# A change to a kernel

A Trainium2 kernel in Tile for eight cores. Each change is traced through the code before it is run; then its result is given, and at the end why.

## The inputs

From the reference program:

~~~python
D_MODEL = 1024
BATCH = 1
SEQ = 512
DEPTH = 1
MEM_LEN = 256
N_BRANCH = 3
CONV_WIDTH = D_MODEL // 2
CONV_TAPS = 3
SSM_WIDTH = D_MODEL // 2
SSM_GROUP = 16
SSM_GROUPS = SSM_WIDTH // SSM_GROUP
SSM_STATE = 64
XATTN_HEADS = 4
XATTN_HEAD_DIM = 128
XATTN_WIDTH = XATTN_HEADS * XATTN_HEAD_DIM
D_FF = 4 * D_MODEL
GATE_COLS = N_BRANCH * D_MODEL
IN_COLS = GATE_COLS + 3 * CONV_WIDTH + SSM_WIDTH + XATTN_WIDTH
ALPHA = (2.0 * DEPTH) ** 0.25
BETA = (8.0 * DEPTH) ** -0.25
LN_EPS = 1e-5
DT_MIN = 1e-3
DT_MAX = 1e-1
kernel_name = "hybrid_gated_conv_s5_xattn_deepnorm"
~~~

The reference program's inputs, by name, type and shape, before any split over the cores:

~~~text
x: bfloat16 [1, 512, 1024]
mem: bfloat16 [1, 256, 1024]
w_in: bfloat16 [1, 1024, 5632]
b_gate: bfloat16 [1, 3072]
conv_w: bfloat16 [1, 3, 512]
w_conv_out: bfloat16 [1, 512, 1024]
ssm_lam_re: bfloat16 [1, 32, 64]
ssm_lam_im: bfloat16 [1, 32, 64]
ssm_log_dt: bfloat16 [1, 32]
ssm_b_re: bfloat16 [1, 32, 64, 16]
ssm_b_im: bfloat16 [1, 32, 64, 16]
ssm_c_re: bfloat16 [1, 32, 16, 64]
ssm_c_im: bfloat16 [1, 32, 16, 64]
ssm_d: bfloat16 [1, 512]
w_glu: bfloat16 [1, 512, 2048]
w_kv: bfloat16 [1, 1024, 1024]
w_xattn_out: bfloat16 [1, 512, 1024]
w_out: bfloat16 [1, 1024, 1024]
ln1_g: bfloat16 [1, 1024]
ln1_b: bfloat16 [1, 1024]
w_up: bfloat16 [1, 1024, 4096]
b_up: bfloat16 [1, 4096]
w_down: bfloat16 [1, 4096, 1024]
b_down: bfloat16 [1, 1024]
ln2_g: bfloat16 [1, 1024]
ln2_b: bfloat16 [1, 1024]
~~~

## The kernel

This version passes the check below. Parts that the changes do not touch are left out, as marked.

~~~python
import math
import ml_dtypes
import numpy as np
import concourse.bass as bass
from concourse import mybir
from concourse.masks import make_identity
AX = ("core_a", "core_b", "hbm")
BF = mybir.dt.bfloat16
F32 = mybir.dt.float32
ALU = mybir.AluOpType
ACT = mybir.ActivationFunctionType
ALPHA = 2.0 ** 0.25
EPS = 1e-5
# ... lines 14 to 36 left out
def kernel(tc, ins, outs):
    nc = tc.nc
    V, S, PE, G, SP = nc.vector, nc.scalar, nc.tensor, nc.gpsimd, nc.sync
    out = outs[0]
    w_in = ins["w_in"][0]
    GROUPS = [list(range(8))]
    pid = SP.partition_id()
    vpid = V.partition_id()
    with tc.sbuf_pool(name="sb", bufs=1) as sb, tc.sbuf_pool(name="wk", bufs=2) as wk, tc.psum_pool(
        name="ps", bufs=1
    ) as ps:
        n_id = [0]
        def T(shape, dt=BF, name=None, tag=None, bufs=1):
            n_id[0] += 1
            nm = name or f"t{n_id[0]}"
            return sb.tile(shape, dt, name=nm, tag=tag or nm, bufs=bufs)
        def mm_ps(shape, dt=F32, tag="mm", bufs=4):
            n_id[0] += 1
            return ps.tile(shape, dt, name=f"p{n_id[0]}", tag=tag, bufs=bufs)
        x_sb = [T([128, 1024], name=f"x{t}", tag="xp", bufs=4) for t in range(4)]
        lamdt = T([128, 2, 2], name="lamdt")
        for t in range(4):
            SP.dma_start(out=x_sb[t][:], in_=ins["x"][0, t * 128 : (t + 1) * 128, :])
        ldt = T([128, 2, 2], name="ldt")
        S.dma_start(out=ldt[:].rearrange("p a g -> p (a g)"), in_=ins["ssm_log_dt"][0].partition_broadcast(128))
        for i, nm in ((1, "ssm_lam_im"), (0, "ssm_lam_re")):
            S.dma_start(out=lamdt[:, i, :], in_=ins[nm][0].rearrange("(a g) p -> (g p) a", a=2))
        ident = T([128, 128], name="ident")
        make_identity(nc, ident[:])
        NN = 5 + NC_
        nvals_i = T([128, NN], mybir.dt.int32, name="nvals_i")
        G.iota(nvals_i[:, 0:5], [[1, 5]], base=0, channel_multiplier=0)
        G.iota(nvals_i[:, 5:NN], [[L, NC_]], base=L, channel_multiplier=0)
        bri = T([128, 2, 2, 16], name="bri")
        for ri, nm in enumerate(("ssm_b_re", "ssm_b_im")):
            G.dma_start(out=bri[:, ri], in_=ins[nm][0].rearrange("(a g) p h -> (g p) a h", a=2))
        cn = T([32, 2, 2, 64], name="cn")
        for ri, nm in enumerate(("ssm_c_re", "ssm_c_im")):
            for a in range(2):
                G.dma_start(
                    out=cn[16 * a : 16 * a + 16, ri, :, :],
                    in_=ins[nm][0, 2 * a : 2 * a + 2, :, :].rearrange("g h p -> h g p"),
                )
# ... lines 80 to 86 stand in the diff
                out=wAB[:, :, s, :],
                in_=w_in[:, bass.ds(pid * 64 + 3072 + 512 * s, 64)].rearrange("(j p) c -> p j c", j=8),
            )
        head = pid // 2
        mem2 = T([128, 2, 1024], name="mem2")
        SP.dma_start(out=mem2[:], in_=ins["mem"][0].rearrange("(t p) c -> p t c", t=2))
        mem_sb = [mem2[:, t, :] for t in range(2)]
        wkv = T([128, 8, 2, 128], name="wkv")
        for s in range(2):
            SP.dma_start(
                out=wkv[:, :, s, :],
                in_=ins["w_kv"][0, :, bass.ds(head * 128 + 512 * s, 128)].rearrange("(j p) c -> p j c", j=8),
            )
        wq = T([128, 8, 128], name="wq")
        SP.dma_start(out=wq[:], in_=w_in[:, bass.ds(head * 128 + 5120, 128)].rearrange("(j p) c -> p j c", j=8))
        SP.dma_start(
# ... lines 103 to 111 stand in the diff
                out=wg[:, :, s, :],
                in_=w_in[:, bass.ds(pid * 128 + 1024 * s, 128)].rearrange("(j p) c -> p j c", j=8),
            )
        wco = T([128, 4, 128], name="wco")
        SP.dma_start(out=wco[:], in_=ins["w_conv_out"][0].rearrange("(p j) c -> p j c", j=4))
        wxo = T([128, 4, 128], name="wxo")
        SP.dma_start(out=wxo[:], in_=ins["w_xattn_out"][0].rearrange("(j p) c -> p j c", j=4))
        wgl = T([128, 4, 2, 128], name="wgl")
        for s in range(2):
            SP.dma_start(
# ... lines 122 to 129 stand in the diff
                out=wout[:, j : j + 2, :],
                in_=ins["w_out"][0, j * 128 : (j + 2) * 128, :].rearrange("(j p) c -> p j c", j=2),
            )
        wup = T([128, 8, 512], name="wup")
        for j in range(0, 8, 4):
            SP.dma_start(
                out=wup[:, j : j + 4, :],
                in_=ins["w_up"][0, j * 128 : (j + 4) * 128, :].rearrange("(j p) c -> p j c", j=4),
            )
        wdn = T([128, 4, 1024], name="wdn", tag="wA")
        for j in range(0, 4, 2):
            SP.dma_start(
                out=wdn[:, j : j + 2, :],
                in_=ins["w_down"][0, j * 128 : (j + 2) * 128, :].rearrange("(j p) c -> p j c", j=2),
# ... lines 144 to 165 stand in the diff
        V.tensor_copy(nvals[:], nvals_i[:])
        xT = T([128, 8, 512], name="xT")
        wsp = T([128, 512], name="wsp")
        V.memset(wsp[:], 0.0)
        pwarm = mm_ps([128, 512])
        def warm(n):
            for _ in range(n):
                PE.matmul(pwarm[:], lhsT=wsp[:, 0:128], rhs=wsp[:], start=True, stop=True)
        def make_xT(t):
            px = mm_ps([128, 8, 128], BF, tag="tp", bufs=2)
            for j in range(8):
                PE.transpose(px[:, j, :], x_sb[t][:, j * 128 : (j + 1) * 128], ident[:])
            V.tensor_copy(xT[:, 0:4, t * 128 : (t + 1) * 128], px[:, 0:4, :])
            S.copy(xT[:, 4:8, t * 128 : (t + 1) * 128], px[:, 4:8, :])
# ... lines 180 to 187 left out
        for g2 in range(2):
            S.activation(out=dtv[64 * g2 : 64 * g2 + 64], in_=ldt[64 * g2 : 64 * g2 + 64, :, g2], func=ACT.Exp)
        den = T([128, 2], F32, name="den")
        t2 = T([128, 2], F32, name="t2")
        V.tensor_tensor(out=den[:], in0=lr, in1=lr, op=ALU.mult)
        V.tensor_tensor(out=t2[:], in0=li, in1=li, op=ALU.mult)
        V.tensor_tensor(out=den[:], in0=den[:], in1=t2[:], op=ALU.add)
        V.reciprocal(den[:], den[:])
        th = T([128, 2], F32, name="th")
        V.tensor_tensor(out=th[:], in0=li, in1=dtv[:], op=ALU.mult)
        ld = T([128, 2], F32, name="ld")
        V.tensor_tensor(out=ld[:], in0=lr, in1=dtv[:], op=ALU.mult)
        kk = T([128, 2], F32, name="kk")
        V.tensor_scalar(out=kk[:], in0=th[:], scalar1=1.0 / TWO_PI, scalar2=MAGIC, op0=ALU.mult, op1=ALU.add)
# ... lines 202 to 208 left out
        V.tensor_scalar(out=kk[:], in0=kk[:], scalar1=-MAGIC, scalar2=None, op0=ALU.add)
        tnh = T([128, 2], F32, name="tnh")
        S.activation(out=tnh[:], in_=ld[:], func=ACT.Tanh, scale=0.5)
        mg = T([128, 5, 2], F32, name="mg")
        S.activation(out=mg[:], in_=lj[:], func=ACT.Exp)
        tr = T([128, 2], F32, name="tr")
        V.scalar_tensor_tensor(out=tr[:], in0=kk[:], scalar=-C1, in1=th[:], op0=ALU.mult, op1=ALU.add)
        V.scalar_tensor_tensor(out=tr[:], in0=kk[:], scalar=-C2, in1=tr[:], op0=ALU.mult, op1=ALU.add)
        V.tensor_scalar(out=tr[:], in0=tr[:], scalar1=1.0 / TWO_PI, scalar2=None, op0=ALU.mult)
        SC = 6.2831845
        def angles(E, lo, hi, nm, extra):
            n = hi - lo
            ang = T([128, 2, n + extra], F32, name=nm + "ang")
            rnd = T([128, 2, n], F32, name=nm + "rnd")
            for a in range(2):
                E.tensor_scalar(out=ang[:, a, 0:n], in0=nvals[:, lo:hi], scalar1=tr[:, a : a + 1], scalar2=None, op0=ALU.mult)
            E.tensor_scalar(out=rnd[:], in0=ang[:, :, 0:n], scalar1=MAGIC, scalar2=None, op0=ALU.add)
            E.tensor_scalar(out=rnd[:], in0=rnd[:], scalar1=-MAGIC, scalar2=None, op0=ALU.add)
            E.tensor_tensor(out=ang[:, :, 0:n], in0=ang[:, :, 0:n], in1=rnd[:], op=ALU.subtract)
# ... lines 228 to 230 left out
            sn = T([128, 2, n + extra], F32, name=nm + "sn")
            cs = T([128, 2, n], F32, name=nm + "cs")
            return ang, rnd, sn, cs
        a5, r5, sn, cs = angles(V, 0, 5, "s5", 1)
        aN, rN, sN, cN = angles(G, 5, NN, "sN", 0)
# ... lines 236 to 238 left out
        for (o, i_) in ((sn, a5), (sN, aN)):
            S.activation(out=o[:], in_=i_[:], func=ACT.Sin, scale=SC)
            if o is sn:
                S.activation(out=cs[:], in_=r5[:], func=ACT.Sin, scale=-SC, bias=half_pi[:, 0:1])
            else:
                S.activation(out=cN[:], in_=rN[:], func=ACT.Sin, scale=-SC, bias=half_pi[:, 0:1])
        cwd = T([64, 4], F32, name="cwd")
        V.tensor_copy(cwd[:], cwb[:])
        cct = T([128, 2, 2, 16], F32, name="cct")
        pcc = mm_ps([128, 2, 32], BF, tag="tp", bufs=2)
        for ri in range(2):
            PE.transpose(pcc[:, ri, :], cn[:, ri, :, :].rearrange("q g p -> q (g p)"), ident[0:32, 0:32])
        V.tensor_copy(cct[:, 0].rearrange("p a h -> p (a h)"), pcc[:, 0, :])
        V.tensor_scalar(out=cct[:, 1].rearrange("p a h -> p (a h)"), in0=pcc[:, 1, :], scalar1=-1.0, scalar2=None, op0=ALU.mult)
        convT = T([64, 512], name="convT")
# ... lines 254 to 271 stand in the diff
            pA = mm_ps([128, 512])
            pB = mm_ps([128, 512])
            for s, p in ((2, pB), (0, pA)):
                for j in range(8):
                    PE.matmul(
                        p[:],
                        lhsT=wAB[:, j, s : s + 2, :].rearrange("p a b -> p (a b)"),
                        rhs=xT[:, j, :],
# ... lines 280 to 282 left out
            ch_sb = T([64, 512], F32, name="ch_sb", tag="f512", bufs=3)
            uT = T([64, 512], name="uT")
            cb_sb = T([64, 512], F32, name="cb_sb", tag="f512", bufs=3)
            S.copy(uT[:], pB[64:128, :])
            S.copy(ch_sb[:], pB[0:64, :])
            S.copy(cb_sb[:], pA[0:64, :])
            sm2 = [128, 2, 2]
            em1 = T([128, 2], F32, name="em1")
            V.tensor_scalar(out=em1[:], in0=tnh[:], scalar1=-1.0, scalar2=1.0, op0=ALU.mult, op1=ALU.add)
            V.reciprocal(em1[:], em1[:])
# ... lines 293 to 301 left out
            V.scalar_tensor_tensor(out=nri[:, 0, :], in0=t2_[:], scalar=-2.0, in1=nri[:, 0, :], op0=ALU.mult, op1=ALU.add)
# ... lines 303 to 318 left out
            def powers(E, n, src, pad, op_r, op_i, nm):
                sh = [128, n, 2, 16]
                pq = [[T(sh, F32, name=f"{nm}{i}{w}") for w in range(2)] for i in range(2)]
                for w in range(2):
                    for i, pw in ((0, ar), (1, ai)):
                        E.tensor_tensor(
                            out=pq[i][w][:],
                            in0=src[:, w].unsqueeze(1).to_broadcast(sh),
                            in1=pw[:, 0:n, :].unsqueeze(3).to_broadcast(sh),
                            op=ALU.mult,
                        )
                for ri, op in ((0, op_r), (1, op_i)):
                    for g2 in range(2):
                        pr = slice(64 * g2, 64 * g2 + 64)
                        o = pad[pr].rearrange("p j (a x) -> p j a x", a=2)[:, :, :, 64 * ri + 16 * g2 : 64 * ri + 16 * g2 + 16]
                        E.tensor_tensor(out=o, in0=pq[0][ri][pr], in1=pq[1][1 - ri][pr], op=op)
            powers(G, 5, cct, cpad, ALU.add, ALU.subtract, "cp")
            powers(V, 4, bb, bpad, ALU.subtract, ALU.add, "bp")
            def blk(pad, j, a, ri):
                o = 128 * a + 64 * ri
                return pad[:, j, o : o + 64]
# ... lines 340 to 343 left out
            for k in range(3):
                G.tensor_scalar(out=dgw[:, k, :], in0=ident[0:64, 0:64], scalar1=cwd[:, k : k + 1], scalar2=None, op0=ALU.mult)
            pcv = mm_ps([64, 512])
            for k in range(3):
                PE.matmul(pcv[:], lhsT=dgw[:, k, :], rhs=pp[:, k : k + 512], start=k == 0, stop=k == 2)
            V.tensor_tensor(out=convT[:], in0=pcv[:], in1=cb_sb[:], op=ALU.mult)
            PAT = dict(repeat="R (i j) f -> S (R i) j f", sizes=dict(j=4))
            send(0, conv_all[:], convT[:], **PAT)
            mT = T([128, 8, 256], name="mT")
            for t in range(2):
                px = mm_ps([128, 8, 128], BF, tag="tp", bufs=2)
                for j in range(8):
# ... lines 356 to 382 stand in the diff
                S.copy(hi[:], p[:, 0:256])
                V.tensor_tensor(out=lo[:], in0=p[:, 0:256], in1=hi[:], op=ALU.subtract)
                return hi, lo
            pk_ = mm_ps([128, 512])
# ... lines 387 to 404 stand in the diff
                for ri in range(2):
                    for tau in range(L):
                        PE.matmul(
                            pinj[:, a, ri, :],
                            lhsT=w1[:, L - 1 - tau, a, ri, :],
                            rhs=uv[:, tau, :],
# ... lines 411 to 415 left out
            ma, mb, mc, md = (T(shm, F32, name=f"mod{i}") for i in range(4))
            V.tensor_tensor(out=ma[:], in0=pinj[:, :, 0, :], in1=ct, op=ALU.mult)
            V.tensor_tensor(out=mb[:], in0=pinj[:, :, 1, :], in1=st_, op=ALU.mult)
            V.tensor_tensor(out=ma[:], in0=ma[:], in1=mb[:], op=ALU.add)
            V.tensor_tensor(out=mc[:], in0=pinj[:, :, 1, :], in1=ct, op=ALU.mult)
            V.tensor_tensor(out=md[:], in0=pinj[:, :, 0, :], in1=st_, op=ALU.mult)
            V.tensor_tensor(out=mc[:], in0=mc[:], in1=md[:], op=ALU.subtract)
            gr = T(shm, F32, name="gr")
            gi = T(shm, F32, name="gi")
            for a in range(2):
                rho = mg[:, 4, a : a + 1].to_broadcast([128, NC_])
                V.tensor_tensor_scan(out=gr[:, a, :], data0=rho, data1=ma[:, a, :], initial=0.0, op0=ALU.mult, op1=ALU.add)
                V.tensor_tensor_scan(out=gi[:, a, :], data0=rho, data1=mc[:, a, :], initial=0.0, op0=ALU.mult, op1=ALU.add)
            stt = T([128, 2, 2, NC_ + 1], name="stt")
            V.memset(stt[:, :, :, 0:1], 0.0)
            V.tensor_tensor(out=ma[:], in0=gr[:], in1=ct, op=ALU.mult)
            V.tensor_tensor(out=mb[:], in0=gi[:], in1=st_, op=ALU.mult)
            V.tensor_tensor(out=stt[:, :, 0, 1 : NC_ + 1], in0=ma[:], in1=mb[:], op=ALU.subtract)
# ... lines 434 to 478 stand in the diff
                psc = mm_ps([128, 512])
                sl = slice(t * 128, (t + 1) * 128)
                PE.matmul(psc[:, 0:256], lhsT=qh[:, sl], rhs=kh[:], start=True, stop=False)
                PE.matmul(psc[:, 0:256], lhsT=qh[:, sl], rhs=kl[:], start=False, stop=False)
                PE.matmul(psc[:, 0:256], lhsT=ql[:, sl], rhs=kh[:], start=False, stop=True)
                mx = T([128, 1], F32, name=f"mx{t}")
                V.tensor_reduce(out=mx[:], in_=psc[:, 0:256], axis=mybir.AxisListType.X, op=ALU.max)
                V.tensor_scalar(out=mx[:], in0=mx[:], scalar1=-scale, scalar2=None, op0=ALU.mult)
                pe_ = T([128, 256], F32, name=f"pe{t}")
                rs = T([128, 1], F32, name=f"rs{t}")
                S.activation(out=pe_[:], in_=psc[:, 0:256], func=ACT.Exp, scale=scale, bias=mx[:, 0:1], accum_out=rs[:])
                V.reciprocal(rs[:], rs[:])
# ... lines 491 to 503 stand in the diff
                    PE.transpose(ppt[:, m, t, :], pns[t][:, m * 128 : (m + 1) * 128], ident[:])
            pT = T([128, 2, 256], name="pT")
            V.tensor_copy(pT[:], ppt[:].rearrange("p m t s -> p m (t s)"))
            po = mm_ps([128, 512])
            for m in range(2):
# ... lines 509 to 518 stand in the diff
                    PE.matmul(pys[:, tau, :], lhsT=kin[:, tau - s, :], rhs=uv[:, s, :], start=s == 0, stop=False)
                for n, (a, ri) in enumerate(((0, 0), (0, 1), (1, 0), (1, 1))):
                    PE.matmul(
                        pys[:, tau, :], lhsT=blk(cpad, tau + 1, a, ri), rhs=stt[:, a, ri, 0:NC_], start=False, stop=n == 3
                    )
            S.activation(
# ... lines 525 to 530 stand in the diff
            m0 = T([128, 512], F32, name="m0", tag="f512", bufs=3)
            V.scalar_tensor_tensor(out=m0[:], in0=tg[:, 0, :], scalar=1.0, in1=pya[:], op0=ALU.add, op1=ALU.mult)
            pyc = mm_ps([128, 512])
            for j in range(4):
                PE.matmul(
                    pyc[:], lhsT=wxo[:, j, :], rhs=o_all[:, 2 * j : 2 * j + 2, :].rearrange("p a f -> p (a f)"), start=j == 0, stop=j == 3
                )
            m2 = T([128, 512], F32, name="m2", tag="f512", bufs=3)
            V.scalar_tensor_tensor(out=m2[:], in0=tg[:, 2, :], scalar=1.0, in1=pyc[:], op0=ALU.add, op1=ALU.mult)
            V.tensor_tensor(out=m0[:], in0=m0[:], in1=m2[:], op=ALU.add)
            pgb = mm_ps([128, 512])
            for j in range(4):
                PE.matmul(pgb[:], lhsT=wgl[:, j, 1, :], rhs=ys_all[:, j, :], start=j == 0, stop=j == 3)
            tb = T([128, 512], F32, name="tb", tag="f512", bufs=3)
            S.activation(out=tb[:], in_=pgb[:], func=ACT.Tanh, scale=0.5)
            V.scalar_tensor_tensor(out=tb[:], in0=tb[:], scalar=1.0, in1=g1[:], op0=ALU.add, op1=ALU.mult)
            pga = mm_ps([128, 512])
            for j in range(4):
                PE.matmul(pga[:], lhsT=wgl[:, j, 0, :], rhs=ys_all[:, j, :], start=j == 0, stop=j == 3)
# ... lines 550 to 620 stand in the diff
            for hf in range(2):
# ... lines 622 to 634 stand in the diff
                S.activation(
# ... lines 636 to 645 stand in the diff
                        PE.matmul(
                            pd[h][:], lhsT=hdn[:, f, 128 * i : 128 * i + 128], rhs=wdn[:, f, h * 512 : (h + 1) * 512], start=f == 0, stop=f == 3
                        )
# ... lines 649 to 671 stand in the diff
~~~

## The check

Each version is built for the chip and then run in the instruction-level simulator with its race detector on. The run must end, and the outputs must be finite and agree with the reference within bounds. A version can fail by a data race, a semaphore race, a deadlock, NaN or inf, wrong values, a read of memory that it has not written, or a refusal by the build. The simulator fills memory that was never written with NaN and refuses most reads of bytes that still belong to an earlier tile. Tile gives a tile its slot at its first write; tiles of one tag take their slots in the order in which the code first writes them, while other ready work may be reordered; a deadlock over slots is found when the kernel is built.

## Change 1, to the kernel above

~~~diff
--- before.py
+++ after.py
@@ -80,7 +80,7 @@
         cwb = T([64, 4], name="cwb")
         G.dma_start(out=cwb[:, 0:3], in_=ins["conv_w"][0].rearrange("k c -> c k"))
         G.dma_start(out=cwb[:, 3:4], in_=ins["ssm_d"].rearrange("o c -> c o"))
-        vrows = T([23, 128], name="vrows")
+        vrows = T([19, 128], name="vrows")
         wAB = T([128, 8, 4, 64], name="wAB")
         for s in range(4):
             SP.dma_start(
@@ -103,9 +103,8 @@
             out=vrows[0:3, :],
             in_=ins["b_gate"].rearrange("o (b f) -> (o b) f", b=3)[:, bass.ds(pid * 128, 128)],
         )
-        SP.dma_start(out=vrows[3:7, :], in_=ins["b_up"].rearrange("o (b f) -> (o b) f", b=4))
-        SP.dma_start(out=vrows[7:15, :], in_=ins["ln1_g"].rearrange("o (b f) -> (o b) f", b=8))
-        SP.dma_start(out=vrows[15:23, :], in_=ins["ln1_b"].rearrange("o (b f) -> (o b) f", b=8))
+        SP.dma_start(out=vrows[3:11, :], in_=ins["ln1_g"].rearrange("o (b f) -> (o b) f", b=8))
+        SP.dma_start(out=vrows[11:19, :], in_=ins["ln1_b"].rearrange("o (b f) -> (o b) f", b=8))
         wg = T([128, 8, 3, 128], name="wg", tag="wA")
         for s in range(3):
             SP.dma_start(
@@ -122,8 +121,6 @@
                 out=wgl[:, :, s, :],
                 in_=ins["w_glu"][0, :, bass.ds(pid * 128 + 1024 * s, 128)].rearrange("(p j) c -> p j c", j=4),
             )
-        xr = T([64, 1024], name="xr")
-        SP.dma_start(out=xr[:], in_=ins["x"][0, bass.ds(pid * 64, 64), :])
         wout = T([128, 8, 1024], name="wout")
         for j in range(0, 8, 2):
             SP.dma_start(
@@ -144,22 +141,23 @@
             )
         bdr = T([1, 1024], name="bdr")
         SP.dma_start(out=bdr[:], in_=ins["b_down"][:, :])
-        g2r = T([128, 512], name="g2r")
-        b2r = T([128, 512], name="b2r")
+        g2r = T([128, 256], name="g2r")
+        b2r = T([128, 256], name="b2r")
         for (dst, nm) in ((g2r, "ln2_g"), (b2r, "ln2_b")):
-            for h in range(2):
+            for q in range(4):
                 SP.dma_start(
-                    out=dst[64 * h : 64 * h + 64, :], in_=ins[nm][0, 512 * h : 512 * h + 512].partition_broadcast(64)
-                )
+                    out=dst[32 * q : 32 * q + 32, :], in_=ins[nm][0, 256 * q : 256 * q + 256].partition_broadcast(32)
+                )
+        bur = T([1, 512], name="bur")
+        SP.dma_start(out=bur[:], in_=ins["b_up"][:, :])
         bpad = T([128, 4, 320], name="bpad")
         cpad = T([128, 5, 320], name="cpad")
         half_pi = T([128, 1], F32, name="half_pi")
         V.memset(half_pi[:], math.pi / 2)
-        eps_t = T([128, 2], F32, name="eps_t")
-        V.memset(eps_t[:, 0:1], 4.0 * EPS)
-        V.memset(eps_t[:, 1:2], EPS)
-        ones = T([1, 64], name="ones")
+        ones = T([1, 32], name="ones")
         V.memset(ones[:], 1.0)
+        onesm = T([128, 128], name="onesm")
+        V.memset(onesm[:], 1.0 / 1024.0)
         V.memset(bpad[:], 0.0)
         V.memset(cpad[:], 0.0)
         nvals = T([128, NN], F32, name="nvals")
@@ -254,18 +252,21 @@
         ysT = T([64, 512], name="ysT")
         oT = T([128, 256], name="oT")
         merged = T([128, 512], name="merged")
-        x1T = T([128, 4, 2, 64], name="x1T")
+        x1T = T([128, 8, 64], name="x1T")
+        gz = [T([128, 4, 64], name=f"gz{i}") for i in range(2)]
+        srow = T([6, 64], name="srow")
+        s_all = T([6, 8, 64], name="s_all")
         parts = [T([128, 1024], name=f"part{i}", tag="xp", bufs=4) for i in range(4)]
-        y_out = T([128, 512], name="y_out")
+        y_out = [T([128, 256], name=f"y_out{i}") for i in range(2)]
         conv_all = T([128, 4, 512], name="conv_all")
         ys_all = T([128, 4, 512], name="ys_all")
         o_all = T([128, 8, 256], name="o_all")
         m_all = T([128, 8, 64], name="m_all")
         x1_all = [T([128, 8, 256], name=f"x1_all{i}") for i in range(2)]
         p_all = [T([128, 1024], name=f"p_all{i}") for i in range(4)]
-        fin = T([128, 8, 512], name="fin")
-        shared = [conv_all, ys_all, o_all, m_all, *x1_all, *p_all, fin]
-        with tc.collective(replica_groups=GROUPS, shared_outs=[t[:] for t in shared], sems=11) as cc:
+        fin = [T([128, 8, 256], name=f"fin{i}") for i in range(2)]
+        shared = [conv_all, ys_all, o_all, m_all, *x1_all, *p_all, *fin, s_all]
+        with tc.collective(replica_groups=GROUPS, shared_outs=[t[:] for t in shared], sems=13) as cc:
             def send(k, dst, src, **pat):
                 inc = cc.remote_dma_broadcast_einops(dst, src, remote_sem=cc.sems[k], **pat)
                 cc.wait_inc(cc.sems[k], inc, acquire=[dst])
@@ -356,27 +357,6 @@
                     PE.transpose(px[:, j, :], mem_sb[t][:, j * 128 : (j + 1) * 128], ident[:])
                 V.tensor_copy(mT[:, 0:4, t * 128 : (t + 1) * 128], px[:, 0:4, :])
                 S.copy(mT[:, 4:8, t * 128 : (t + 1) * 128], px[:, 4:8, :])
-            w1 = T([64, 4, 2, 2, 128], name="w1")
-            for j in range(4):
-                pw = mm_ps([64, 4, 128], BF, tag="tp", bufs=2)
-                for a in range(2):
-                    for ri in range(2):
-                        PE.transpose(pw[:, 2 * a + ri, :], blk(bpad, j, a, ri), ident[:])
-                (V.tensor_copy if j % 2 else S.copy)(w1[:, j].rearrange("c a r s -> c (a r) s"), pw[:])
-            pk = mm_ps([64, 4, 64], F32, tag="sm", bufs=2)
-            for n, (a, ri) in enumerate(((0, 0), (0, 1), (1, 0), (1, 1))):
-                PE.matmul(pk[:], lhsT=blk(bpad, 0, a, ri), rhs=cpad[:, 0:4, 128 * a + 64 * ri : 128 * a + 64 * ri + 64], start=n == 0, stop=n == 3)
-            kin = T([64, 4, 64], name="kin")
-            dg = T([64, 64], F32, name="dg")
-            V.tensor_scalar(out=dg[:], in0=ident[0:64, 0:64], scalar1=cwd[:, 3:4], scalar2=None, op0=ALU.mult)
-            V.tensor_tensor(out=kin[:, 0, :], in0=pk[:, 0, :], in1=dg[:], op=ALU.add)
-            V.tensor_copy(kin[:, 1:4, :], pk[:, 1:4, :])
-            vt = T([128, 23], F32, name="vt")
-            pv = mm_ps([128, 23], BF, tag="tp", bufs=2)
-            PE.transpose(pv[:], vrows[:], ident[0:23, 0:23])
-            V.tensor_copy(vt[:], pv[:])
-            bgh = T([128, 3], F32, name="bgh")
-            V.tensor_scalar(out=bgh[:], in0=vt[:, 0:3], scalar1=0.5, scalar2=None, op0=ALU.mult)
             def hilo(p, nm):
                 hi = T([128, 256], name=nm + "h")
                 lo = T([128, 256], name=nm + "l")
@@ -387,18 +367,19 @@
             for j in range(8):
                 PE.matmul(pk_[:, 0:256], lhsT=wkv[:, j, 0, :], rhs=mT[:, j, :], start=j == 0, stop=j == 7)
             kh, kl = hilo(pk_, "k")
-            v_sb = T([128, 2, 128], name="v_sb")
-            pvv = mm_ps([128, 512])
-            for t in range(2):
-                for j in range(8):
-                    PE.matmul(
-                        pvv[:, t * 128 : (t + 1) * 128],
-                        lhsT=mT[:, j, t * 128 : (t + 1) * 128],
-                        rhs=wkv[:, j, 1, :],
-                        start=j == 0,
-                        stop=j == 7,
-                    )
-            V.tensor_copy(v_sb[:].rearrange("p a b -> p (a b)"), pvv[:, 0:256])
+            xh = T([128, 8, 256], name="xh")
+            V.tensor_copy(xh[:], xT[:, :, bass.ds((vpid % 2) * 256, 256)])
+            pq = mm_ps([128, 512])
+            for j in range(8):
+                PE.matmul(pq[:, 0:256], lhsT=wq[:, j, :], rhs=xh[:, j, :], start=j == 0, stop=j == 7)
+            qh, ql = hilo(pq, "q")
+            w1 = T([64, 4, 2, 2, 128], name="w1")
+            for j in range(4):
+                pw = mm_ps([64, 4, 128], BF, tag="tp", bufs=2)
+                for a in range(2):
+                    for ri in range(2):
+                        PE.transpose(pw[:, 2 * a + ri, :], blk(bpad, j, a, ri), ident[:])
+                (V.tensor_copy if j % 2 else S.copy)(w1[:, j].rearrange("c a r s -> c (a r) s"), pw[:])
             uv = uT[:].rearrange("c (n l) -> c l n", l=L)
             pinj = mm_ps([128, 2, 2, NC_], tag="sm", bufs=2)
             for a in range(2):
@@ -434,45 +415,36 @@
             V.tensor_tensor(out=mc[:], in0=gr[:], in1=st_, op=ALU.mult)
             V.tensor_tensor(out=md[:], in0=gi[:], in1=ct, op=ALU.mult)
             V.tensor_tensor(out=stt[:, :, 1, 1 : NC_ + 1], in0=mc[:], in1=md[:], op=ALU.add)
-            def hilo_ident(n, c, nm):
-                c_hi = float(np.float32(c).astype(ml_dtypes.bfloat16))
-                hi = T([n, n], name=nm + "h")
-                lo = T([n, n], name=nm + "l")
-                G.tensor_scalar(out=hi[:], in0=ident[0:n, 0:n], scalar1=c_hi, scalar2=None, op0=ALU.mult)
-                G.tensor_scalar(out=lo[:], in0=ident[0:n, 0:n], scalar1=c - c_hi, scalar2=None, op0=ALU.mult)
-                return hi, lo
-            ia2 = hilo_ident(64, 2.0 * ALPHA, "ia2")
-            ia1 = hilo_ident(128, ALPHA, "ia1")
-            pairm = T([128, 128], F32, name="pairm")
-            for q in range(2):
-                for r in range(2):
-                    G.tensor_scalar(
-                        out=pairm[64 * q : 64 * q + 64, 64 * r : 64 * r + 64],
-                        in0=ident[64 * q : 64 * q + 64, 64 * q : 64 * q + 64],
-                        scalar1=0.5,
-                        scalar2=None,
-                        op0=ALU.mult,
+            v_sb = T([128, 2, 128], name="v_sb")
+            pvv = mm_ps([128, 512])
+            for t in range(2):
+                for j in range(8):
+                    PE.matmul(
+                        pvv[:, t * 128 : (t + 1) * 128],
+                        lhsT=mT[:, j, t * 128 : (t + 1) * 128],
+                        rhs=wkv[:, j, 1, :],
+                        start=j == 0,
+                        stop=j == 7,
                     )
-            rmod_i = T([128, 1], mybir.dt.int32, name="rmod_i")
-            G.iota(rmod_i[:], [[0, 1]], base=0, channel_multiplier=1)
-            V.tensor_scalar(out=rmod_i[:], in0=rmod_i[:], scalar1=15, scalar2=None, op0=ALU.bitwise_and)
-            rmod = T([128, 1], F32, name="rmod")
-            V.tensor_copy(rmod[:], rmod_i[:])
-            sel = T([128, 4, 64], name="sel")
-            coli = T([128, 64], mybir.dt.int32, name="coli")
-            G.iota(coli[:], [[1, 64]], base=0, channel_multiplier=0)
-            colf = T([128, 64], F32, name="colf")
-            V.tensor_copy(colf[:], coli[:])
-            for i in range(4):
-                V.tensor_scalar(
-                    out=sel[:, i, :], in0=colf[:], scalar1=float(-16 * i), scalar2=rmod[:, 0:1], op0=ALU.add, op1=ALU.is_equal
-                )
-            xh = T([128, 8, 256], name="xh")
-            V.tensor_copy(xh[:], xT[:, :, bass.ds((vpid % 2) * 256, 256)])
-            pq = mm_ps([128, 512])
-            for j in range(8):
-                PE.matmul(pq[:, 0:256], lhsT=wq[:, j, :], rhs=xh[:, j, :], start=j == 0, stop=j == 7)
-            qh, ql = hilo(pq, "q")
+            V.tensor_copy(v_sb[:].rearrange("p a b -> p (a b)"), pvv[:, 0:256])
+            vt = T([128, 19], F32, name="vt")
+            pv = mm_ps([128, 19], BF, tag="tp", bufs=2)
+            PE.transpose(pv[:], vrows[:], ident[0:19, 0:19])
+            V.tensor_copy(vt[:], pv[:])
+            gb6 = T([128, 8, 6], name="gb6")
+            V.tensor_scalar(
+                out=gb6[:, :, 0:3], in0=vt[:, 3:11].unsqueeze(2).to_broadcast([128, 8, 3]), scalar1=-1.0, scalar2=None, op0=ALU.mult
+            )
+            V.tensor_copy(gb6[:, :, 3:6], vt[:, 11:19].unsqueeze(2).to_broadcast([128, 8, 3]))
+            bgh = T([128, 3], F32, name="bgh")
+            V.tensor_scalar(out=bgh[:], in0=vt[:, 0:3], scalar1=0.5, scalar2=None, op0=ALU.mult)
+            tg = T([128, 3, 512], F32, name="tg")
+            def gate(b):
+                pg = mm_ps([128, 512])
+                for j in range(8):
+                    PE.matmul(pg[:], lhsT=wg[:, j, b, :], rhs=xT[:, j, :], start=j == 0, stop=j == 7)
+                S.activation(out=tg[:, b, :], in_=pg[:], func=ACT.Tanh, scale=0.5, bias=bgh[:, b : b + 1])
+            gate(0)
             scale = 128.0 ** -0.5
             pns = []
             for t in range(2):
@@ -491,13 +463,59 @@
                 pn = T([128, 256], name=f"pn{t}")
                 V.tensor_scalar(out=pn[:], in0=pe_[:], scalar1=rs[:, 0:1], scalar2=None, op0=ALU.mult)
                 pns.append(pn)
-            tg = T([128, 3, 512], F32, name="tg")
-            def gate(b):
-                pg = mm_ps([128, 512])
-                for j in range(8):
-                    PE.matmul(pg[:], lhsT=wg[:, j, b, :], rhs=xT[:, j, :], start=j == 0, stop=j == 7)
-                S.activation(out=tg[:, b, :], in_=pg[:], func=ACT.Tanh, scale=0.5, bias=bgh[:, b : b + 1])
-            gate(0)
+            pk = mm_ps([64, 4, 64], F32, tag="sm", bufs=2)
+            for n, (a, ri) in enumerate(((0, 0), (0, 1), (1, 0), (1, 1))):
+                PE.matmul(pk[:], lhsT=blk(bpad, 0, a, ri), rhs=cpad[:, 0:4, 128 * a + 64 * ri : 128 * a + 64 * ri + 64], start=n == 0, stop=n == 3)
+            kin = T([64, 4, 64], name="kin")
+            dg = T([64, 64], F32, name="dg")
+            V.tensor_scalar(out=dg[:], in0=ident[0:64, 0:64], scalar1=cwd[:, 3:4], scalar2=None, op0=ALU.mult)
+            V.tensor_tensor(out=kin[:, 0, :], in0=pk[:, 0, :], in1=dg[:], op=ALU.add)
+            V.tensor_copy(kin[:, 1:4, :], pk[:, 1:4, :])
+            def hilo_ident(n, c, nm):
+                c_hi = float(np.float32(c).astype(ml_dtypes.bfloat16))
+                hi = T([n, n], name=nm + "h")
+                lo = T([n, n], name=nm + "l")
+                G.tensor_scalar(out=hi[:], in0=ident[0:n, 0:n], scalar1=c_hi, scalar2=None, op0=ALU.mult)
+                G.tensor_scalar(out=lo[:], in0=ident[0:n, 0:n], scalar1=c - c_hi, scalar2=None, op0=ALU.mult)
+                return hi, lo
+            ia2 = hilo_ident(128, 2.0 * ALPHA, "ia2")
+            ia1 = hilo_ident(128, ALPHA, "ia1")
+            pi = T([128, 1], mybir.dt.int32, name="pi")
+            G.iota(pi[:], [[0, 1]], base=0, channel_multiplier=1)
+            def pmod(n, nm):
+                t_i = T([128, 1], mybir.dt.int32, name=nm + "i")
+                V.tensor_scalar(out=t_i[:], in0=pi[:], scalar1=n - 1, scalar2=None, op0=ALU.bitwise_and)
+                t_f = T([128, 1], F32, name=nm)
+                V.tensor_copy(t_f[:], t_i[:])
+                return t_f
+            pm16, pm32 = pmod(16, "pm16"), pmod(32, "pm32")
+            coli = T([128, 4, 32], mybir.dt.int32, name="coli")
+            G.iota(coli[:], [[0, 4], [1, 32]], base=0, channel_multiplier=0)
+            colf = T([128, 4, 32], F32, name="colf")
+            V.tensor_copy(colf[:], coli[:])
+            quadm = T([128, 4, 32], F32, name="quadm")
+            V.tensor_scalar(out=quadm[:], in0=colf[:], scalar1=pm32[:, 0:1], scalar2=0.25, op0=ALU.is_equal, op1=ALU.mult)
+            sel = T([128, 2, 32], name="sel")
+            for i in range(2):
+                V.tensor_scalar(
+                    out=sel[:, i, :], in0=colf[:, 0, :], scalar1=float(-16 * i), scalar2=pm16[:, 0:1], op0=ALU.add, op1=ALU.is_equal
+                )
+            pf = T([128, 1], F32, name="pf")
+            V.tensor_copy(pf[:], pi[:])
+            is_mu, is_sd, m3 = (T([128, 1], F32, name=f"msk{i}") for i in range(3))
+            V.tensor_scalar(out=is_mu[:], in0=pf[:], scalar1=3.0, scalar2=None, op0=ALU.is_lt)
+            V.tensor_scalar(out=is_sd[:], in0=is_mu[:], scalar1=-1.0, scalar2=1.0, op0=ALU.mult, op1=ALU.add)
+            V.scalar_tensor_tensor(out=m3[:], in0=is_sd[:], scalar=-3.0, in1=pf[:], op0=ALU.mult, op1=ALU.add)
+            mv_lo, mv_hi, st_lo, st_hi = (T([128, 1], F32, name=f"msk{i}") for i in range(3, 7))
+            for lo, hi, c in ((mv_lo, mv_hi, 1.0), (st_lo, st_hi, 2.0)):
+                V.tensor_scalar(out=lo[:], in0=m3[:], scalar1=c, scalar2=None, op0=ALU.is_equal)
+                V.tensor_scalar(out=hi[:], in0=lo[:], scalar1=-1.0, scalar2=1.0, op0=ALU.mult, op1=ALU.add)
+            sd6 = T([1, 6], name="sd6")
+            V.memset(sd6[:, 0:3], 0.0)
+            V.memset(sd6[:, 3:6], 1.0)
+            xTo = T([128, 8, 64], name="xTo")
+            V.tensor_copy(xTo[:], xT[:, :, bass.ds(vpid * 64, 64)])
+            gate(1)
             ppt = mm_ps([128, 2, 2, 128], BF, tag="tp", bufs=2)
             for t in range(2):
                 for m in range(2):
@@ -509,10 +527,6 @@
                 PE.matmul(po[:, 0:256], lhsT=v_sb[:, m, :], rhs=pT[:, m, :], start=m == 0, stop=m == 1)
             V.tensor_copy(oT[:], po[:, 0:256])
             send(1, o_all[:], oT[:], repeat="R p f -> S p R f")
-            gate(1)
-            g1 = T([128, 512], F32, name="g1")
-            G.tensor_scalar(out=g1[:], in0=tg[:, 1, :], scalar1=0.5, scalar2=0.5, op0=ALU.mult, op1=ALU.add)
-            gate(2)
             pys = mm_ps([64, L, NC_], tag="sm", bufs=2)
             for tau in range(L):
                 for s in range(tau + 1):
@@ -525,6 +539,9 @@
                 out=ysT[:].rearrange("c (n l) -> c l n", l=L), in_=pys[:], func=ACT.Gelu_apprx_tanh
             )
             send(2, ys_all[:], ysT[:], **PAT)
+            g1 = T([128, 512], F32, name="g1")
+            G.tensor_scalar(out=g1[:], in0=tg[:, 1, :], scalar1=0.5, scalar2=0.5, op0=ALU.mult, op1=ALU.add)
+            gate(2)
             pya = mm_ps([128, 512])
             for j in range(4):
                 PE.matmul(pya[:], lhsT=wco[:, j, :], rhs=conv_all[:, j, :], start=j == 0, stop=j == 3)
@@ -550,71 +567,67 @@
             V.tensor_tensor(out=tb[:], in0=tb[:], in1=pga[:], op=ALU.mult)
             V.tensor_tensor(out=merged[:], in0=tb[:], in1=m0[:], op=ALU.add)
             send(3, m_all[:], merged[:], rearrange="R p (S f) -> S p R f")
-            def norm_stats(p, eps, nm):
-                st6 = T([128, 6], F32, name=nm + "6")
-                V.bn_stats(st6[:], p[:])
-                mv = T([128, 2], F32, name=nm + "mv")
-                V.bn_aggr(mv[:], st6[:])
-                me = T([128, 2], F32, name=nm + "me")
-                V.tensor_copy(me[:, 0:1], mv[:, 0:1])
-                V.scalar_tensor_tensor(
-                    out=me[:, 1:2], in0=mv[:, 0:1], scalar=mv[:, 0:1], in1=mv[:, 1:2], op0=ALU.mult, op1=ALU.add
-                )
-                pm = mm_ps([128, 2], tag="sm", bufs=2)
-                PE.matmul(pm[:], lhsT=pairm[:], rhs=me[:], start=True, stop=True)
-                mc_ = T([128, 3], F32, name=nm + "mc")
-                V.tensor_copy(mc_[:, 0:2], pm[:])
-                V.scalar_tensor_tensor(
-                    out=mc_[:, 2:3], in0=mc_[:, 0:1], scalar=mc_[:, 0:1], in1=mc_[:, 1:2], op0=ALU.mult, op1=ALU.subtract
-                )
-                rstd = T([128, 2], F32, name=nm + "rs")
-                S.activation(out=rstd[:, 0:1], in_=mc_[:, 2:3], func=ACT.Sqrt, scale=-1.0, bias=eps)
-                V.reciprocal(rstd[:, 0:1], rstd[:, 0:1])
-                V.scalar_tensor_tensor(
-                    out=rstd[:, 1:2], in0=mc_[:, 0:1], scalar=-1.0, in1=rstd[:, 0:1], op0=ALU.mult, op1=ALU.mult
-                )
-                return mc_[:, 0:1], rstd[:, 0:1], rstd[:, 1:2]
-            pr_ = mm_ps([128, 512])
-            for h in range(2):
-                hs = slice(h * 512, (h + 1) * 512)
-                ph = pr_[64 * h : 64 * h + 64, :]
-                PE.matmul(ph, lhsT=ia2[0][:], rhs=xr[:, hs], start=True, stop=False)
-                PE.matmul(ph, lhsT=ia2[1][:], rhs=xr[:, hs], start=False, stop=False)
-            for j in range(8):
-                for h in range(2):
-                    hs = slice(h * 512, (h + 1) * 512)
-                    PE.matmul(
-                        pr_[64 * h : 64 * h + 64, :], lhsT=m_all[:, j, :], rhs=wout[:, j, hs], start=False, stop=j == 7
-                    )
-            mu1, rs1, nb1 = norm_stats(pr_, eps_t[:, 0:1], "n1")
-            zn = T([128, 512], name="zn")
-            V.tensor_scalar(
-                out=zn[:, 0:256], in0=pr_[:, 0:256], scalar1=mu1, scalar2=rs1, op0=ALU.subtract, op1=ALU.mult
-            )
-            S.activation(out=zn[:, 256:512], in_=pr_[:, 256:512], func=ACT.Identity, scale=rs1, bias=nb1)
+            pcg = mm_ps([6, 512], tag="tp", bufs=2)
+            for k in range(8):
+                PE.matmul(pcg[:], lhsT=gb6[:, k, :], rhs=wup[:, k, :], start=k == 0, stop=False)
+            PE.matmul(pcg[:], lhsT=sd6[:], rhs=bur[:], start=False, stop=True)
+            cgh = T([6, 512], name="cgh")
+            S.copy(cgh[:], pcg[:])
+            cgl = T([6, 512], F32, name="cgl")
+            V.tensor_tensor(out=cgl[:], in0=pcg[:], in1=cgh[:], op=ALU.subtract)
+            V.tensor_scalar(out=cgl[:], in0=cgl[:], scalar1=st_lo[0:6, 0:1], scalar2=None, op0=ALU.mult)
+            cga = T([6, 512], name="cga")
+            V.scalar_tensor_tensor(out=cga[:], in0=cgh[:], scalar=st_hi[0:6, 0:1], in1=cgl[:], op0=ALU.mult, op1=ALU.add)
+            pz = mm_ps([128, 8, 64], tag="sm", bufs=2)
+            zz = T([128, 8, 2, 64], name="zz")
             for hf in range(2):
-                pz = mm_ps([128, 2, 128], BF, tag="tp", bufs=2)
-                for q in range(2):
-                    jj = 2 * hf + q
-                    PE.transpose(pz[:, q, :], zn[:, jj * 128 : (jj + 1) * 128], ident[:])
-                for q in range(2):
-                    jj = 2 * hf + q
-                    for h in range(2):
-                        k = jj + 4 * h
-                        src = pz[:, q, 64 * h : 64 * h + 64]
-                        if h == 0 or hf == 0:
-                            V.tensor_scalar(
-                                out=x1T[:, jj, h, :], in0=src, scalar1=vt[:, 7 + k : 8 + k], scalar2=vt[:, 15 + k : 16 + k], op0=ALU.mult, op1=ALU.add
-                            )
-                        else:
-                            S.activation(
-                                out=x1T[:, jj, h, :], in_=src, func=ACT.Identity, scale=vt[:, 7 + k : 8 + k], bias=vt[:, 15 + k : 16 + k]
-                            )
-                send(
-                    4 + hf,
-                    x1_all[hf][:],
-                    x1T[:, 2 * hf : 2 * hf + 2].rearrange("p a h b -> p (a h b)"),
-                    repeat="R p f -> S p R f",
+                ks = slice(4 * hf, 4 * hf + 4)
+                for k in range(4 * hf, 4 * hf + 4):
+                    for w in range(2):
+                        PE.matmul(pz[:, k, :], lhsT=ia2[w][:], rhs=xTo[:, k, :], start=w == 0, stop=False)
+                    for j in range(8):
+                        PE.matmul(
+                            pz[:, k, :], lhsT=wout[:, j, k * 128 : (k + 1) * 128], rhs=m_all[:, j, :], start=False, stop=j == 7
+                        )
+                V.tensor_tensor(
+                    out=gz[hf][:], in0=pz[:, ks, :], in1=vt[:, 3 + 4 * hf : 7 + 4 * hf].unsqueeze(2).to_broadcast([128, 4, 64]), op=ALU.mult
+                )
+                send(4 + hf, x1_all[hf][:], gz[hf][:].rearrange("p a b -> p (a b)"), repeat="R p f -> S p R f")
+                S.copy(zz[:, ks, 0, :], pz[:, ks, :])
+                S.activation(out=zz[:, ks, 1, :], in_=pz[:, ks, :], func=ACT.Square)
+            pst = mm_ps([128, 2, 64], tag="tp", bufs=2)
+            for k in range(8):
+                PE.matmul(pst[:], lhsT=onesm[:], rhs=zz[:, k, :, :], start=k == 0, stop=k == 7)
+            mu = T([128, 64], F32, name="mu")
+            V.tensor_copy(mu[:], pst[:, 0, :])
+            vr = T([128, 64], F32, name="vr")
+            V.tensor_tensor(out=vr[:], in0=mu[:], in1=mu[:], op=ALU.mult)
+            V.tensor_tensor(out=vr[:], in0=pst[:, 1, :], in1=vr[:], op=ALU.subtract)
+            V.tensor_scalar(out=vr[:], in0=vr[:], scalar1=0.0, scalar2=4.0 * EPS, op0=ALU.max, op1=ALU.add)
+            rstd = T([128, 64], F32, name="rstd")
+            G.tensor_scalar(out=rstd[:], in0=vr[:], scalar1=-0.5, scalar2=None, op0=ALU.pow)
+            sv, sl, sh = T([6, 64], F32, name="sv"), T([6, 64], F32, name="sl"), T([6, 64], name="sh")
+            V.tensor_tensor(out=sv[:], in0=vr[0:6, :], in1=rstd[0:6, :], op=ALU.mult)
+            V.tensor_scalar(out=sv[:], in0=sv[:], scalar1=is_sd[0:6, 0:1], scalar2=None, op0=ALU.mult)
+            V.scalar_tensor_tensor(out=sv[:], in0=mu[0:6, :], scalar=is_mu[0:6, 0:1], in1=sv[:], op0=ALU.mult, op1=ALU.add)
+            V.tensor_copy(sh[:], sv[:])
+            V.tensor_tensor(out=sl[:], in0=sv[:], in1=sh[:], op=ALU.subtract)
+            V.tensor_scalar(out=sl[:], in0=sl[:], scalar1=mv_lo[0:6, 0:1], scalar2=None, op0=ALU.mult)
+            V.scalar_tensor_tensor(out=srow[:], in0=sh[:], scalar=mv_hi[0:6, 0:1], in1=sl[:], op0=ALU.mult, op1=ALU.add)
+            send(11, s_all[:], srow[:], repeat="R p f -> S p R f")
+            rv = T([128, 64], F32, name="rv")
+            V.tensor_tensor(out=rv[:], in0=rstd[:], in1=rstd[:], op=ALU.mult)
+            selv = T([128, 2, 2, 32], name="selv")
+            for pc in range(2):
+                V.tensor_tensor(
+                    out=selv[:, pc], in0=sel[:], in1=rv[:, 32 * pc : 32 * pc + 32].unsqueeze(1).to_broadcast([128, 2, 32]), op=ALU.mult
+                )
+            xn = T([128, 8, 64], F32, name="xn")
+            V.tensor_tensor(out=xn[:], in0=pz[:], in1=mu[:].unsqueeze(1).to_broadcast([128, 8, 64]), op=ALU.subtract)
+            V.tensor_tensor(out=xn[:], in0=xn[:], in1=rstd[:].unsqueeze(1).to_broadcast([128, 8, 64]), op=ALU.mult)
+            for k in range(8):
+                S.activation(
+                    out=x1T[:, k, :], in_=xn[:, k, :], func=ACT.Identity, scale=vt[:, 3 + k : 4 + k], bias=vt[:, 11 + k : 12 + k]
                 )
             hdn = T([128, 4, 512], name="hdn")
             pu = [mm_ps([128, 512]) for _ in range(4)]
@@ -622,13 +635,16 @@
                 xv = x1_all[hf][:].rearrange("p r (a b) -> p a r b", a=4)
                 for f in range(4):
                     for q in range(4):
-                        k = 2 * hf + q // 2 + 4 * (q % 2)
+                        PE.matmul(
+                            pu[f][:], lhsT=wup[:, 4 * hf + q, f * 128 : (f + 1) * 128], rhs=xv[:, q, :, :], start=hf == 0 and q == 0, stop=False
+                        )
+                    if hf == 1:
                         PE.matmul(
                             pu[f][:],
-                            lhsT=wup[:, k, f * 128 : (f + 1) * 128],
-                            rhs=xv[:, q, :, :],
-                            start=hf == 0 and q == 0,
-                            stop=hf == 1 and q == 3,
+                            lhsT=cga[:, f * 128 : (f + 1) * 128],
+                            rhs=s_all[:].rearrange("p r b -> p (r b)"),
+                            start=False,
+                            stop=True,
                         )
             for f in range(4):
                 rl = wk.tile([128, 512], BF, name="rl")
@@ -636,10 +652,24 @@
                     out=rl[:].rearrange("p (i s r) -> p s i r", i=4, r=16),
                     in_=pu[f][:].rearrange("p (s i r) -> p s i r", i=4, r=16),
                     func=ACT.Relu,
-                    bias=vt[:, 3 + f : 4 + f],
                 )
                 V.tensor_tensor(out=hdn[:, f, :], in0=rl[:], in1=rl[:], op=ALU.mult)
-            for i in range(4):
+            def base(pc):
+                acc = mm_ps([128, 256], tag="sm", bufs=2)
+                for q in range(4):
+                    aq = acc[32 * q : 32 * q + 32, :]
+                    PE.matmul(aq, lhsT=ones[:], rhs=bdr[:, 256 * q : 256 * q + 256], start=True, stop=False)
+                    for k in range(2):
+                        for w in ia1:
+                            PE.matmul(
+                                aq[:, k * 128 : (k + 1) * 128],
+                                lhsT=x1T[:, 2 * q + k, 32 * pc : 32 * pc + 32],
+                                rhs=w[:],
+                                start=False,
+                                stop=False,
+                            )
+                return acc
+            def down(i):
                 pd = [mm_ps([128, 512]) for _ in range(2)]
                 for h in range(2):
                     for f in range(4):
@@ -649,23 +679,45 @@
                 V.tensor_copy(parts[i][:, 0:512], pd[0][:])
                 S.copy(parts[i][:, 512:1024], pd[1][:])
                 send(6 + i, p_all[i][:], parts[i][:], rearrange="R (S r) f -> S (R r) f")
-            acc = mm_ps([128, 512], tag="sm", bufs=2)
-            for h in range(2):
-                ah = acc[64 * h : 64 * h + 64, :]
-                PE.matmul(ah, lhsT=ones[:], rhs=bdr[:, 512 * h : 512 * h + 512], start=True, stop=False)
-                for jj in range(4):
-                    for w in ia1:
-                        PE.matmul(ah[:, jj * 128 : (jj + 1) * 128], lhsT=x1T[:, jj, h, :], rhs=w[:], start=False, stop=False)
-            for i in range(4):
-                for h in range(2):
-                    PE.matmul(
-                        acc[64 * h : 64 * h + 64, :], lhsT=sel[:, i, :], rhs=p_all[i][:, h * 512 : (h + 1) * 512], start=False, stop=i == 3
-                    )
-            mu2, rs2, nb2 = norm_stats(acc, eps_t[:, 1:2], "n2")
-            z2 = T([128, 512], F32, name="z2")
-            V.scalar_tensor_tensor(out=z2[:], in0=acc[:], scalar=mu2, in1=g2r[:], op0=ALU.subtract, op1=ALU.mult)
-            V.scalar_tensor_tensor(out=y_out[:], in0=z2[:], scalar=rs2, in1=b2r[:], op0=ALU.mult, op1=ALU.add)
-            send(10, fin[:], y_out[:], repeat="R p f -> S p R f")
-            ov = out[0].rearrange("(s p) c -> p s c", s=8)
-            SP.dma_start(out=ov[:, :, 0:512], in_=fin[0:64])
-            S.dma_start(out=ov[:, :, 512:1024], in_=fin[64:128])
+            def finish(pc, acc):
+                for i in range(2):
+                    for q in range(4):
+                        PE.matmul(
+                            acc[32 * q : 32 * q + 32, :],
+                            lhsT=selv[:, pc, i, :],
+                            rhs=p_all[2 * pc + i][:, 256 * q : 256 * q + 256],
+                            start=False,
+                            stop=i == 1,
+                        )
+                nm = f"n{pc}"
+                st6 = T([128, 6], F32, name=nm + "6")
+                V.bn_stats(st6[:], acc[:])
+                me = T([128, 2], F32, name=nm + "mv")
+                V.bn_aggr(me[:], st6[:])
+                V.scalar_tensor_tensor(
+                    out=me[:, 1:2], in0=me[:, 0:1], scalar=me[:, 0:1], in1=me[:, 1:2], op0=ALU.mult, op1=ALU.add
+                )
+                pm = mm_ps([128, 2], tag="tp", bufs=2)
+                PE.matmul(pm[:], lhsT=quadm[:].rearrange("p a b -> p (a b)"), rhs=me[:], start=True, stop=True)
+                mc_ = T([128, 4], F32, name=nm + "mc")
+                V.tensor_copy(mc_[:, 0:2], pm[:])
+                V.scalar_tensor_tensor(
+                    out=mc_[:, 2:3], in0=mc_[:, 0:1], scalar=mc_[:, 0:1], in1=mc_[:, 1:2], op0=ALU.mult, op1=ALU.subtract
+                )
+                V.tensor_scalar(out=mc_[:, 2:3], in0=mc_[:, 2:3], scalar1=-1.0, scalar2=0.0, op0=ALU.mult, op1=ALU.max)
+                G.tensor_scalar(out=mc_[:, 3:4], in0=mc_[:, 2:3], scalar1=EPS, scalar2=-0.5, op0=ALU.add, op1=ALU.pow)
+                z2 = T([128, 256], F32, name=nm + "z")
+                V.scalar_tensor_tensor(out=z2[:], in0=acc[:], scalar=mc_[:, 0:1], in1=g2r[:], op0=ALU.subtract, op1=ALU.mult)
+                V.scalar_tensor_tensor(out=y_out[pc][:], in0=z2[:], scalar=mc_[:, 3:4], in1=b2r[:], op0=ALU.mult, op1=ALU.add)
+                send((10, 12)[pc], fin[pc][:], y_out[pc][:], repeat="R p f -> S p R f")
+                ov = out[0].rearrange("(s p r) (q c) -> p q r s c", s=8, p=2, q=4)
+                for q in range(4):
+                    (SP if q % 2 == 0 else S).dma_start(out=ov[pc, q], in_=fin[pc][32 * q : 32 * q + 32])
+            acc0 = base(0)
+            down(0)
+            down(1)
+            acc1 = base(1)
+            down(2)
+            finish(0, acc0)
+            down(3)
+            finish(1, acc1)
~~~

### Trace

1. Hunks in diff order.
- `vrows` goes from 23 to 19 rows: `b_up` leaves, ln1_g lands on rows 3:11 and ln1_b on 11:19.
- `xr` and its load go.
- `g2r`/`b2r` become [128,256] in four 32-partition quarters. `bur` is new, `eps_t` goes, `ones` becomes [1,32], `onesm` is new.
- `x1T`, `gz`, `srow`, `s_all`, `y_out` and `fin` are reshaped or new. `sems` goes from 11 to 13.
- `w1`, `pk`/`kin`, `vt`, `pvv` and `xh`/`pq` move. `pk` (tag `sm`) is now written after `pinj`.
- The constants are rebuilt: `ia2` at 128, `sel` [128,2,32], `quadm`, the masks, `sd6`, `xTo`.
- `gate(0)` and `gate(1)` move earlier; `g1` and `gate(2)` move after `send(2)`.
- The first norm is deferred: `pcg`, `pz`, `pst`, sends 4, 5 and 11, and `selv`.
- `pu` gains a K=6 term and Relu loses its bias. The tail is split into `base`, `down` and `finish`, with sends 10 and 12.

2. `vrows`: 3 + 8 + 8 = 19 rows, all loaded. `PE.transpose(pv[:], vrows[:], ident[0:19, 0:19])` gives `vt[p, 3+k]` = g[128k+p] and `vt[p, 11+k]` = b[128k+p]. The count of 19 two-byte elements is odd; the Trainium skill's PSUM page says such a transpose zeroes the half-word after the last element. That half-word lies outside `pv`, so the read is unaffected. Later indices are `3 + k` and `11 + k`, with k=7 reaching 10 and 18.

3. Could `wdn` deadlock? `wg` and `wdn` share tag `wA` with one slot, so the `wdn` load waits for `gate(2)`, now later; `bdr`, `g2r` and `bur` follow it on SP in code order. Work up to `gate(2)` reads `wg`, `xT`, `bgh`, the scores and `uv`, none of them loaded after `wdn`. `bur` is first read by `pcg`, after `gate(2)`. The first PE read of a received buffer is `conv_all` in `pya`, also after `gate(2)`. No cycle appears, even if sends were to share that queue.

4. PSUM totals are `mm` 4 + `tp` 2 + `sm` 2 = 8 banks.
- `sm` first writes run `pinj`, `pk`, `pys`, `pz`, `acc0`, `acc1`. `pys` waits for the `ma..md` reads of `pinj`. `pz` waits for `kin`, which reads `pk`. `acc0` waits for the Gelu. `acc1` waits for `xn`, the last reader of `pz`. Each release precedes its successor.
- `tp` ends `pv`, `ppt`, `pcg` (6 x 512 fp32 = 2 KiB), `pst`, `pm`, `pm`. The second `pm` needs `pst` and the first `pm` released in turn, which earlier reads do.
- `mm`: the four `pu` tiles follow `pya`, `pyc`, `pgb`, `pga`, all read before `send(3)`. Nothing else of `mm` is written until a Relu read frees a `pu` slot, then `pd` takes pairs.

5. `pz` holds eight groups in one bank. Group k opens with `start=w == 0` and closes with `stop=j == 7`; then k+1 opens and clears the bank's bits. Only bits are cleared, not data, and group k is already complete. Would the ia2 matmul of k=1, ready before `m_all`, jump ahead of k=0's tail? All are TensorE writes to one bank of one tile, which keep queue order. The hf=1 matmuls against V and S reads of columns 0:4 are same-bank pairs of different engines, which Tile serializes.

6. `acc` in `base`: for q=0..3 output partitions are 32q..32q+31, one quadrant each. `start=True` on the `ones`/`bdr` matmul covers all 256 columns, so the bits are set before the `start=False` matmuls. Start partition 96 at q=3 with M=32 is a legal column tile by the Trainium skill's TensorE page. Column k*128 of quarter q is feature (2q+k)*128, matching `x1T[:, 2 * q + k, ...]` and `bdr[:, 256q...]`. `finish` adds with `start=False`; the bits in `acc0` are untouched by `down(0..2)`, which use other banks.

7. Algebra of the deferred norm. `pz[:,k,:]` is 2·ALPHA·x + Wout·m in feature-major form; `xTo` takes tokens `vpid * 64`, the same rows `xr` held. With z, mu and sd = sqrt(var + 4 EPS), the pre-activation times sd is W(gz) - mu·Wg + sd·(Wb + b_up).
- `gb6` columns 0:3 are -g and 3:6 are b; `sd6` adds `bur` to rows 3:6 only.
- `srow` rows 0:3 are mu and 3:6 are `vr`·`rstd` = sd.
- m3 is 0,1,2 per triple. The stat's low part sits at m3=1, the coefficient's at m3=2, giving hi·hi, hi·lo and lo·hi.
- Relu then square leaves a factor sd², and `selv` multiplies by `rv` = rstd², per local token. Every partition of `mu` and `rstd` holds the same row because `onesm` fills all 128 columns. The signs and factors agree.

8. Does the single-pass variance lose too much? `zz` is bf16, averaged over 1024 entries in fp32, then `max 0` and `+ 4 EPS`. Random rounding near 2^-9 averages down, and the residual mean is modest. `selv` carries one bf16 rounding, the size already present in `hdn` and `parts`. Large drift is not visible.

9. Layout of exchanges. Send 4+hf: `gz` [128,256] into [128,8,256]; `xv[:, q]` is chunk 4hf+q, matching `wup[:, 4 * hf + q]`. `s_all` flattens as (r b), the column order of `pu`. `p_all[2pc+i]` row 16R+r pairs with `sel` column 16i+r, token 32pc+16i+r. `fin[pc]` partition 32q+r maps to `ov[pc, q]` = [r, s, c], row 64s+32pc+r, column 256q+c. Correct.

10. Semaphores: sends use 0..3, 4, 5, 11, 6, 7, 8, 10, 9, 12, thirteen distinct indices each used once. `finish(0)` precedes `down(3)` on every core, so core-to-core waits see one order; it reads `p_all[0]` and `[1]`, sent before. All new received tiles are in `shared`. Whether the helper limits a six-partition source is not shown.

11. Operand legality. `cgl`, `gz`, `vr` and `xn` each take one PSUM input. G computes only from SBUF, such as `vr`, `mc_` and `ident`. The pow on G is a new ALU operation; the Trainium skill does not say it is barred, so it stays a small open risk. All pointer scalars `[0:6]` start at partition 0 with their streams. `quadm` and `me` are both fp32. Rebinding `sl` to a tile comes after the last slice use in the score loop. `pi` does not hide `math.pi`.

12. Removed names: `xr`, `eps_t`, `pairm`, `zn` and `norm_stats` have no printed reader left. Large SBUF additions are `zz`, `xn`, `cgl` at 2 KiB and several at 1 KiB; `xr` and halved `g2r`/`b2r` give back 3 KiB. The total cannot be formed from the printed lines, and growth is about ten KiB.

13. Weighing: no printed line yields a certain fault. The riskiest new access is the shared `pz` bank across eight groups, closed by `stop=j == 7` before the next start and by same-bank ordering. Remaining doubts are the builder's view of pow on G and of the six-partition send. The forecast is a pass.

Verdict before the run: it passes the check (chance of passing: 80 in 100).

### Result

The version was refused by the build.

~~~text
AssertionError: tensor_scalar on nc.gpsimd: op0=pow and op1=bypass must each be one of bypass, add, subtract, mult, max, min, is_equal, is_gt, is_ge, is_le, is_lt, the Pool engine's TENSOR_SCALAR op set (neuron-cc: NCC_IXCG966 "Instruction engine check failed (Pool)"; a bit-vector op pair is a Vector-engine-only form there, NCC_IBIR766). not_equal and the bit-vector ops run on nc.vector.tensor_scalar; divide, pow, mod and abs_max on neither engine's tensor_scalar
~~~

## Trying a fix

The message refuses `tensor_scalar` on `nc.gpsimd` with `op0=pow` and `op1=bypass`. That is the change's new line for `rstd`, which has `scalar2=None`. Step 11 of the trace left this operation open as a small risk. The message bars pow from the Vector engine's `tensor_scalar` too, so changing `G` to `V` is no cure. The same slip stands in `finish`, where `mc_[:, 3:4]` is made with `op0=ALU.add, op1=ALU.pow`. A repair has to supply 1/sqrt(`vr`) and 1/sqrt(variance + EPS) by legal operations. The kernel before the change used a ScalarE `Sqrt` followed by `V.reciprocal`. `vr` already holds 4.0 * EPS; the second place needs its EPS added first.

~~~diff
--- before.py
+++ after.py
@@ -606,5 +606,6 @@
             V.tensor_scalar(out=vr[:], in0=vr[:], scalar1=0.0, scalar2=4.0 * EPS, op0=ALU.max, op1=ALU.add)
             rstd = T([128, 64], F32, name="rstd")
-            G.tensor_scalar(out=rstd[:], in0=vr[:], scalar1=-0.5, scalar2=None, op0=ALU.pow)
+            S.activation(out=rstd[:], in_=vr[:], func=ACT.Sqrt)
+            V.reciprocal(rstd[:], rstd[:])
             sv, sl, sh = T([6, 64], F32, name="sv"), T([6, 64], F32, name="sl"), T([6, 64], name="sh")
             V.tensor_tensor(out=sv[:], in0=vr[0:6, :], in1=rstd[0:6, :], op=ALU.mult)
@@ -706,5 +707,7 @@
                 )
                 V.tensor_scalar(out=mc_[:, 2:3], in0=mc_[:, 2:3], scalar1=-1.0, scalar2=0.0, op0=ALU.mult, op1=ALU.max)
-                G.tensor_scalar(out=mc_[:, 3:4], in0=mc_[:, 2:3], scalar1=EPS, scalar2=-0.5, op0=ALU.add, op1=ALU.pow)
+                V.tensor_scalar(out=mc_[:, 2:3], in0=mc_[:, 2:3], scalar1=EPS, scalar2=None, op0=ALU.add)
+                S.activation(out=mc_[:, 3:4], in_=mc_[:, 2:3], func=ACT.Sqrt)
+                V.reciprocal(mc_[:, 3:4], mc_[:, 3:4])
                 z2 = T([128, 256], F32, name=nm + "z")
                 V.scalar_tensor_tensor(out=z2[:], in0=acc[:], scalar=mc_[:, 0:1], in1=g2r[:], op0=ALU.subtract, op1=ALU.mult)
~~~

No printed pow remains. Both arguments of `Sqrt` are at least EPS, so the reciprocals are finite, and `vr` times `rstd` is still the deviation that `srow` sends. No tile or PSUM slot is added. `finish(0)` takes its root on ScalarE before its output DMA waits for the peers, so no cycle between cores appears. The first refusal may still hide another, such as the six-partition send or the bf16 statistics; these carry most of the remaining risk. Chance of passing: 77 in 100.

The patched version passed the check.

The run confirms that the build accepts both roots and that the outputs stay within bounds; it does not test either hunk alone, and the patched version was not run on a chip. The patch cures the fault for the check: each power is replaced by an equivalent root and reciprocal. It gives up computing these powers on Pool and brings ScalarE `Sqrt` back into both norms; the rest of the change stands.

## Why change 1 failed

The rule comes from the message: each operation of a Pool `tensor_scalar` must be in a listed set, and the power is legal in neither engine's form of that instruction. The builder asserts on the line itself, before anything is simulated. The kernel before the change took its roots in `norm_stats` with `S.activation(... func=ACT.Sqrt ...)` and `V.reciprocal`, and so asked no `tensor_scalar` for a power.

On a chip. The build refuses this version, so no program exists and nothing reaches a chip.

The trace in hindsight. Step 11 failed. It met the deciding operation and let it pass as "a small open risk" without checking it against the operations allowed to that instruction. Step 13 repeats it as a remaining doubt and still forecasts a pass. Its statement that no printed line yields a certain fault was false, since both `pow` lines are printed and neither is legal. The `pz` bank that it ranked as riskiest stands unchanged in the patched version. The printed code gave a warning: the removed `norm_stats` used `Sqrt` plus `V.reciprocal`, and every printed Pool `tensor_scalar` of the kernel before the change uses only `mult`, `add` or `mult` followed by `add`. The exact operation set is in the message, not in the printed code.

Step 4 erred in a detail that decides nothing: with two `tp` slots the two `pm` tiles need the slots of `pcg` and `pst`, so the second `pm` does not need the first one released. Step 11 also cited one `pow` without quoting either line or separating the two instructions. Step 8 closed precision on "not visible" without a bound; the patched version keeps that bf16 arithmetic and passes. The six-partition send left open in step 10 also stands in the patched version.

To carry over. When a change gives an instruction a new ALU operation, check both `op0` and `op1` against the set allowed for that engine and that instruction form. Here `tensor_scalar` takes `pow` on neither Pool nor Vector, while `Sqrt` on ScalarE with `V.reciprocal` built and passed.
